# A change to a kernel

A Trainium2 kernel in Tile for eight cores. Each change is traced through the code before it is run; then its result is given, and at the end why.

## The inputs

From the reference program:

~~~python
D_MODEL = 1024
BATCH = 1
SEQ = 4096
DEPTH = 1
CHUNK = 64
MEM_LEN = 256
D_MIX = D_MODEL
HEAD_DIM = 64
SSM_WIDTH = D_MIX // 2
SSM_HEADS = SSM_WIDTH // HEAD_DIM
SSM_GROUPS = 2
SSM_STATE = 128
CONV_WIDTH = 4
CONV_DIM = SSM_WIDTH + 2 * SSM_GROUPS * SSM_STATE
SSM_IN = CONV_DIM + SSM_WIDTH + SSM_HEADS
RWKV_WIDTH = D_MIX // 4
RWKV_HEADS = RWKV_WIDTH // HEAD_DIM
DECAY_LORA = 64
AAA_LORA = 64
RWKV_IN = 4 * RWKV_WIDTH + DECAY_LORA + AAA_LORA
XATTN_WIDTH = D_MIX - SSM_WIDTH - RWKV_WIDTH
XATTN_HEADS = XATTN_WIDTH // HEAD_DIM
XATTN_IN = 2 * XATTN_WIDTH
IN_WIDTH = SSM_IN + RWKV_IN + XATTN_IN
NORM_EPS = 1e-6
LNX_EPS = 64e-5
L2_EPS = 1e-12
kernel_name = "hymba_ssd_rwkv7_memxattn_trunk"
_first_inputs = setup_float32
_narrow_inputs = setup_float32
~~~

The reference program's inputs, by name, type and shape, before any split over the cores:

~~~text
x: bfloat16 [1, 4096, 1024]
mem: bfloat16 [1, 256, 1024]
mem_norm_w: bfloat16 [1024]
w_mem_kv: bfloat16 [1024, 512]
pre_norm_w: bfloat16 [1, 1024]
w_in: bfloat16 [1, 1024, 3208]
conv_w: bfloat16 [1, 4, 1024]
conv_b: bfloat16 [1, 1024]
dt_bias: bfloat16 [1, 8]
a_log: bfloat16 [1, 8]
d_skip: bfloat16 [1, 8]
ssm_norm_w: bfloat16 [1, 512]
shift_mu: bfloat16 [1, 1152]
w0: bfloat16 [1, 256]
w2: bfloat16 [1, 64, 256]
a0: bfloat16 [1, 256]
a2: bfloat16 [1, 64, 256]
k_k: bfloat16 [1, 256]
k_a: bfloat16 [1, 256]
r_k: bfloat16 [1, 4, 64]
lnx_w: bfloat16 [1, 256]
lnx_b: bfloat16 [1, 256]
w_out: bfloat16 [1, 1024, 1024]
post_norm_w: bfloat16 [1, 1024]
~~~

## The kernel

This version passes the check below. Parts that the changes do not touch are left out, as marked.

~~~python
import numpy as np
import concourse.bass as bass
import concourse.tile as tile
from concourse import mybir
from concourse.libnrt import CoreAddress, get_dma_mask_from_physical, logical_to_physical_core_id
F32 = mybir.dt.float32
BF = mybir.dt.bfloat16
AF = mybir.ActivationFunctionType
OP = mybir.AluOpType
AX = mybir.AxisListType
T = 512
NT = 4
D = 1024
KC = 8
CX, CB, CC, CZ, CDT = 0, 512, 768, 1024, 1536
CR = 1544
CK, CV, CG, CL = CR + 256, CR + 512, CR + 768, CR + 1024
CQ = CR + 1152
CXG = CQ + 256
IN_W = 3208
GROUPS = [list(range(8))]
def input_shard_spec():
    return {}
def kernel(tc, ins, outs):
    nc = tc.nc
    V, S, G, PE, SP = nc.vector, nc.scalar, nc.gpsimd, nc.tensor, nc.sync
# ... lines 27 to 34 left out
    SU = (si < ti).astype(np.float32)
    U = (si <= ti).astype(np.float32)
    SL = (si > ti).astype(np.float32)
# ... lines 38 to 51 left out
        def __init__(self, eng, fixed, rate):
            self.eng, self.fixed, self.rate, self.t = eng, fixed, rate, 0.0
        def __getattr__(self, name):
            fn = getattr(self.eng, name)
            def call(*a, **k):
                o = k.get("out", a[0] if a else None)
                try:
                    n = 1
                    for d in o.shape[1:]:
                        n *= d
                    self.t += self.fixed + n * self.rate
                except (AttributeError, TypeError):
                    pass
                return fn(*a, **k)
            return call
    V = Meter(nc.vector, 65.0, 0.8)
    S = Meter(nc.scalar, 90.0, 0.85)
    def evac(dst, src, scale=None):
        lag = V.t - S.t
        if abs(lag) > 3000:
            V.t = S.t = 0.0
            V.t = 3000.0 if lag > 0 else 0.0
            S.t = 3000.0 if lag < 0 else 0.0
        if S.t <= V.t:
            S.activation(dst, src, AF.Copy)
        else:
            V.tensor_copy(out=dst, in_=src)
    from contextlib import ExitStack
    with ExitStack() as es:
        cp = es.enter_context(tc.sbuf_pool(name="const", bufs=1))
        wp = es.enter_context(tc.sbuf_pool(name="work", bufs=2))
        pp = es.enter_context(tc.psum_pool(name="ps", bufs=6))
        tp = es.enter_context(tc.psum_pool(name="tp", bufs=2))
        def ps():
            return pp.tile([128, 512], F32, name="ps", tag="ps")
        def tps():
            return tp.tile([128, 1024], BF, name="tps", tag="tps")
        def b1024(name):
            return wp.tile([128, D], BF, name=name, tag="b1024", bufs=5)
        def b512(name):
            return wp.tile([128, 512], BF, name=name, tag="b512", bufs=5)
        def f512(name):
            return wp.tile([128, 512], F32, name=name, tag="f512", bufs=2)
        x2 = x[0]
        def load_x(i):
            t = b1024("xrow")
            SP.dma_start(out=t[:], in_=x2[bass.ds(pid * 512 + i * 128, 128), :])
            return t
        cb = cp.tile([128, 8 * 128], BF, name="cb")
        pn = cp.tile([8, 128], BF, name="pn")
        xh = b1024("xh")
        tabt = cp.tile([128, 80], F32, name="tabt")
        cft = cp.tile([128, 256], F32, name="cft")
# ... lines 105 to 110 left out
        ident = cb[:, 0:128]
# ... lines 112 to 119 left out
        prow = cp.tile([128, 128], BF, name="prow")
        V.memset(prow[:], 0.0)
        r0 = 0
        PR = {}
        def prow_load(names, eng):
            nonlocal r0, prow
            for nm, n in names:
                fl = ins[nm][:]
                while len(fl.shape) > 1:
                    fl = fl.flatten_outer_dims() if len(fl.shape) > 2 else fl.rearrange("a b -> (a b)")
                eng.dma_start(out=prow[r0 % 128:r0 % 128 + n, :], in_=fl.rearrange("(n p) -> n p", p=128))
                PR[nm] = r0
                r0 += n
        prow_load([("shift_mu", 9), ("k_k", 2), ("k_a", 2), ("w0", 2), ("a0", 2), ("r_k", 2)], SP)
        win = ins["w_in"][0].rearrange("(c p) n -> p c n", p=128)
        wR = cp.tile([128, KC, CL - CDT], BF, name="wR", tag="W1")
        w3 = cp.tile([128, KC, 1152], BF, name="w3", tag="W3")
        wC = cp.tile([128, KC, 1024], BF, name="wC", tag="sC")
        wkv = cp.tile([128, KC, 512], BF, name="wkv", tag="sK")
# ... lines 139 to 141 left out
        prow = prow2 = cp.tile([128, 128], BF, name="prow2")
# ... lines 143 to 145 left out
        def bcast_row(name, n, src, eng):
            t = cp.tile([128, n], BF, name=name)
            eng.dma_start(out=t[:], in_=src.partition_broadcast(128))
            return t
        def vec(nm):
            fl = ins[nm]
            return fl[0] if len(fl.shape) == 2 else fl[:]
        w2p = cp.tile([128, 256], BF, name="w2p")
        a2p = cp.tile([128, 256], BF, name="a2p")
# ... lines 155 to 165 left out
        for i in range(2):
            mrow = cp.tile([128, D], BF, name=f"mrow{i}", tag=f"mq{i}")
# ... lines 168 to 174 left out
        def wcol(c, col, n=128):
            if col >= CL:
                return w3[:, c, col - CL:col - CL + n]
            if col >= CDT:
                return wR[:, c, col - CDT:col - CDT + n]
            if col >= CZ:
                return w3[:, c, 640 + col - CZ:640 + col - CZ + n]
            return wC[:, c, col:col + n]
        dp = cp.tile([128, 64], F32, name="dp")
        V.memset(dp[:, 40:41], 1e-6)
        V.memset(dp[:, 43:44], 1.0)
        EPS, ONE = dp[:, 40:41], dp[:, 43:44]
        def rsqrt_act(dst, src, scale, bias):
            t = wp.tile([128, 16], F32, name="rsq_t", tag="rsq_t")
            n, np_ = src.shape[-1], src.shape[0]
            S.activation(t[0:np_, 0:n], src, AF.Ln, bias=bias, scale=scale)
            S.activation(dst, t[0:np_, 0:n], AF.Exp, scale=-0.5)
        I32 = mybir.dt.int32
        def rsqrt_dve(dst, src, scale, bias):
            n = src.shape[-1]
            t = wp.tile([128, 64], F32, name="nwt", tag="nwt", bufs=3)
            v, y, w = t[:, 0:n], t[:, 16:16 + n], t[:, 32:32 + n]
            V.tensor_scalar(v, src, scale, bias, OP.mult, OP.add)
            V.tensor_scalar(w.bitcast(I32), v.bitcast(I32), 1, None, OP.arith_shift_right)
            V.tensor_scalar(y.bitcast(I32), w.bitcast(I32), -1, 0x5F3759DF, OP.mult, OP.add)
            for k in range(2):
                V.scalar_tensor_tensor(w, y, -0.5, y, OP.mult, OP.mult)
                V.tensor_tensor(w, w, v, OP.mult)
                V.scalar_tensor_tensor(dst if k == 1 else y, w, 1.5, y, OP.add, OP.mult)
        HO = 4
        hT = cp.tile([128, KC, HO + T], BF, name="hT", tag="sH")
        junk = cp.tile([128, D], BF, name="junk")
        def norm_T(src, npart, pw, dst, mask=None, dve=False, sq_dve=False):
            if sq_dve:
                junk2 = wp.tile([128, D], BF, name="junk2", tag="xs", bufs=2)
            ss = wp.tile([128, 1], F32, name="ss", tag="ss")
            if sq_dve:
                V.scalar_tensor_tensor(junk2[0:npart, :], src, 1.0, src, OP.mult, OP.mult, accum_out=ss[0:npart, :])
            else:
                S.activation(junk[0:npart, :], src, AF.Square, accum_out=ss[0:npart, :])
            rs = wp.tile([128, 1], F32, name="rs", tag="rs")
            if dve:
                rsqrt_dve(rs[:], ss[:], 1.0 / D, 1e-6)
            else:
                rsqrt_act(rs[0:npart, :], ss[0:npart, :], 1.0 / D, EPS[0:npart, :])
            if mask is not None:
                V.tensor_tensor(rs[0:npart, :], rs[0:npart, :], mask[0:npart, :], OP.mult)
            xs = wp.tile([128, D], BF, name="xs", tag="xs", bufs=2)
            V.tensor_scalar(xs[0:npart, :], src, rs[0:npart, :], None, OP.mult)
            t = tps()
            for c in range(KC):
                PE.transpose(t[:, c * 128:c * 128 + npart], xs[0:npart, c * 128:(c + 1) * 128], ident[0:npart, 0:npart])
            V.tensor_tensor(dst, t[:].rearrange("p (c q) -> p c q", c=KC)[:, :, 0:npart],
                            pw.unsqueeze(2).to_broadcast([128, KC, npart]), OP.mult)
        warm = ps()
        def warmup(n):
            for _ in range(n):
                PE.matmul(warm[:], lhsT=ident, rhs=cb[:, 0:512], start=True, stop=True)
# ... lines 233 to 235 left out
        prn = cp.tile([128, 8], F32, name="prn")
        V.tensor_copy(out=prn[:], in_=ptp[:, 0:8])
# ... lines 238 to 243 left out
        par = cp.tile([128, 192], F32, name="par")
        V.tensor_copy(out=par[:, 0:32], in_=ptp[:, 0:32])
        def P1(nm, i):
            return par[:, PR[nm] + i:PR[nm] + i + 1]
        def PN(nm, a, b):
            return par[:, PR[nm] + a:PR[nm] + b]
        mu2 = cp.tile([128, 9, 2], F32, name="mu2")
        V.tensor_scalar(mu2[:, :, 0], PN("shift_mu", 0, 9), -1.0, 1.0, OP.mult, OP.add)
        V.tensor_copy(out=mu2[:, :, 1], in_=PN("shift_mu", 0, 9))
# ... lines 253 to 257 left out
        hcw = cp.tile([128, 40], F32, name="hcw")
        NDVE = 3
        def params2():
            ptp2 = tps()
            PE.transpose(ptp2[:, 0:64], prow2[0:64, :], ident[0:64, 0:64])
            V.tensor_copy(out=par[:, 128:192], in_=ptp2[:, 0:64])
            V.tensor_scalar(dp[:, 27:29], PN("lnx_b", 0, 2), 0.5, None, OP.mult)
            V.tensor_scalar(hcw[:], PN("conv_w", 0, 40), 0.5, None, OP.mult)
        def proj(col):
            p = ps()
            for c in range(KC):
                PE.matmul(p[:], lhsT=wcol(c, col), rhs=hT[:, c, HO:HO + T], start=(c == 0), stop=(c == KC - 1))
            return p
        rt = {"r0": (CR, 0), "r1": (CR + 128, 1), "k0": (CK, 2), "k1": (CK + 128, 3), "v0": (CV, 4),
              "v1": (CV + 128, 5), "g0": (CG, 6), "g1": (CG + 128, 7), "lat": (CL, 8)}
        halcs = cp.tile([128, 8, 4], BF, name="halcs")
        halrs = cp.tile([128, 9], BF, name="halrs")
# ... lines 275 to 288 left out
        def rP(nm):
            col, f = rt[nm]
            p = proj(col)
            A1 = b512("A1")
            A2 = wp.tile([128, 2 + T], BF, name="A2", tag="Ur", bufs=3)
            S.activation(A1[:], p[:], AF.Copy, scale=mu2[:, f, 0:1])
            S.activation(A2[:, 2:2 + T], p[:], AF.Copy, scale=mu2[:, f, 1:2])
            G.tensor_copy(out=A2[:, 1:2], in_=halrs[:, f:f + 1])
            return A1, A2
        def rS(st, dst, eng=None):
            A1, A2 = st
            (eng or V).tensor_tensor(dst[:], A1[:], A2[:, 1:1 + T], OP.add)
            return dst
        KE = cp.tile([128, 4, T], BF, name="KE", tag="sY")
        NE = cp.tile([128, 4, T], BF, name="NE", tag="sE")
        kk = [KE[:, 0, :], KE[:, 1, :]]
        kb = [KE[:, 2, :], KE[:, 3, :]]
        sm = cp.tile([128, 16, 32], F32, name="sm")
        u_, au, e1, l1, dt_, dA, acs, eacs, dte, nacs, tot, a8 = [sm[:, k, :] for k in range(12)]
        etot = sm[:, 12, :]
        dAh = cp.tile([128, 2, 32], BF, name="dAh")
        def b8(t8):
            return t8.unsqueeze(1).to_broadcast([128, 4, 8])
        def v48(t):
            return t.rearrange("p (i h) -> p i h", i=4)
        def dt_mm():
# ... lines 315 to 324 left out
            S.activation(a8[:, 0:8], alog[:], AF.Exp)
            V.tensor_scalar(a8[:, 0:8], a8[:, 0:8], -1.0, None, OP.mult)
            V.tensor_tensor(v48(dA), v48(dt_), b8(a8[:, 0:8]), OP.mult)
            V.tensor_copy(out=dAh[:, 0, :], in_=dA)
            V.tensor_tensor(dAh[:, 1, :], dA, dAh[:, 0, :], OP.subtract)
            V.tensor_tensor(dA, dAh[:, 0, :], dAh[:, 1, :], OP.add)
        def dt_cum():
            acp = ps()
            PE.matmul(acp[:, 0:32], lhsT=triu, rhs=dA, start=True, stop=True)
            PE.matmul(acp[:, 32:64], lhsT=ones32, rhs=dA, start=True, stop=True)
            V.tensor_copy(out=acs, in_=acp[:, 0:32])
            V.tensor_scalar(nacs, acp[:, 0:32], -1.0, None, OP.mult)
            V.tensor_copy(out=tot, in_=acp[:, 32:64])
            S.activation(eacs, acs, AF.Exp)
            V.tensor_tensor(dte, tot, acs, OP.subtract)
            S.activation(dte, dte, AF.Exp)
            V.tensor_tensor(dte, dte, dt_, OP.mult)
            S.activation(etot, tot, AF.Exp)
        def k_shift(f, st):
            rS(st, KE[:, 2 + f])
            sq = b512("sq")
            S.activation(sq[:], kb[f], AF.Square, scale=dp[:, 9 + f:10 + f])
            return sq
        def k_norm(f, sq):
            n2 = ps()
            PE.matmul(n2[:], lhsT=bdm, rhs=sq[:], start=True, stop=True)
            ln = f512("lnk")
            V.tensor_scalar(ln[:], n2[:], 1e-18, None, OP.max)
            S.activation(ln[:], ln[:], AF.Ln)
            ri = b512("rik")
            S.activation(ri[:], ln[:], AF.Exp, scale=-0.5)
            V.scalar_tensor_tensor(kk[f], kb[f], dp[:, 9 + f:10 + f], ri[:], OP.mult, OP.mult)
# ... lines 357 to 366 left out
        tl = cp.tile([128, T], BF, name="tl", tag="tl")
# ... lines 368 to 370 left out
        rst = cp.tile([128, T], BF, name="rst", tag="rst")
        G.memset(rst[:], 1.0)
        G.memset(rst[:].rearrange("p (i t) -> p i t", i=NT)[:, :, 0:1], 0.0)
        EM = float(-np.exp(-0.5) * 0.5)
        Dc, km, BT, KT = [], [], [], []
        epall = cp.tile([128, 2, NT, 130], BF, name="epall", tag="ep")
        Epos = [epall[:, 0], epall[:, 1]]
        bon = cp.tile([128, 16], F32, name="bon")
        AZ = cp.tile([128, 2, NT, 2, 2, 128], BF, name="AZ")
        for f in range(2):
            G.memset(AZ[0:64, f, :, 1, :, :], 0.0)
            G.memset(AZ[64:128, f, :, 0, :, :], 0.0)
        HP = [slice(0, 64), slice(64, 128)]
        def decay():
            F2 = range(2)
# ... lines 386 to 392 left out
            for f in F2:
                t = f512("thw")
                S.activation(t[:], wps[f][:], AF.Tanh, bias=dp[:, 15 + f:16 + f], scale=0.5)
                V.tensor_scalar(t[:], t[:], EM, EM, OP.mult, OP.add)
                th.append(t)
            for f in F2:
                t = b512("tha")
                S.activation(t[:], aps[f][:], AF.Tanh, bias=dp[:, 17 + f:18 + f], scale=0.5)
                tha.append(t)
                p_ = wp.tile([128, 512], F32, name="pc", tag="pc", bufs=2)
                V.tensor_tensor_scan(p_[:], rst[:], th[f][:], 0.0, OP.mult, OP.add)
                pc.append(p_)
            for f in F2:
                S.activation(NE[:, f, :], pc[f][:], AF.Exp, scale=-1.0)
                b_ = cp.tile([128, T], BF, name=f"bt{f}", tag=f"bt{f}")
                V.tensor_scalar(b_[:], tha[f][:], -0.5, -0.5, OP.mult, OP.add)
                V.tensor_tensor(b_[:], b_[:], kk[f], OP.mult)
                bt.append(b_)
            for f in F2:
                ep = Epos[f]
                G.memset(ep[:, :, 1:2], 1.0)
                S.activation(ep[:, :, 2:130], pc[f][:].rearrange("p (i t) -> p i t", i=NT), AF.Exp)
                V.tensor_tensor(bt[f][:], bt[f][:], NE[:, f, :], OP.mult)
                BT.append(bt[f])
            for f in F2:
                for h in range(2):
                    V.tensor_tensor(AZ[HP[h], f, :, h, 0, :], kk[f][HP[h], :].rearrange("p (i t) -> p i t", i=NT),
                                    Epos[f][HP[h], :, 1:129], OP.mult)
            for f in F2:
                kmo = cp.tile([128, T], BF, name=f"km{f}", tag=f"km{f}")
                V.tensor_scalar(kmo[:], tha[f][:], dp[:, 11 + f:12 + f], dp[:, 13 + f:14 + f], OP.mult, OP.add)
                V.tensor_tensor(kmo[:], kmo[:], kb[f], OP.mult)
                km.append(kmo)
                kt = cp.tile([128, T], BF, name=f"kt{f}", tag=f"kt{f}")
                V.tensor_tensor(kt[:], kmo[:], NE[:, f, :], OP.mult)
                KT.append(kt)
                dc = cp.tile([128, NT], F32, name=f"dc{f}")
                S.activation(dc[:], pc[f][:].rearrange("p (i t) -> p i t", i=NT)[:, :, 127], AF.Exp)
                Dc.append(dc)
        def r_fin(f, st):
            rb = NE[:, 2 + f, :]
            rS(st, rb)
            for h in range(2):
                (V if h else G).tensor_tensor(AZ[HP[h], f, :, h, 1, :], rb[HP[h], :].rearrange("p (i t) -> p i t", i=NT),
                                              Epos[f][HP[h], :, 2:130], OP.mult)
        def r_prod(f):
            rb = NE[:, 2 + f, :]
            pr = b512("prod")
            V.scalar_tensor_tensor(pr[:], rb, P1("r_k", f), km[f][:], OP.mult, OP.mult)
            return pr
        def bonus(f, pr):
            pb = ps()
            for i in range(NT):
                for h in range(2):
                    PE.matmul(pb[:, i * 2 + h:i * 2 + h + 1], lhsT=pr[:, i * 128:(i + 1) * 128],
                              rhs=bdm[:, h * 64:h * 64 + 1], start=True, stop=True)
            V.tensor_scalar(bon[:].rearrange("p (i f h) -> p i f h", i=NT, f=2)[:, :, f, :],
                            pb[:, 0:8].rearrange("p (i h) -> p i h", i=NT), 0.5, None, OP.mult)
        vT = cp.tile([128, 2, T], BF, name="vT", tag="sV")
        def v_fin(f, st):
            rS(st, vT[:, f])
        def gate(p, dst):
            th = b512("thg")
            S.activation(th[:], p[:], AF.Tanh, scale=0.5)
            V.scalar_tensor_tensor(dst, th[:], 1.0, p[:], OP.add, OP.mult)
        rg = cp.tile([128, 2, T], BF, name="rg")
# ... lines 459 to 469 left out
        halos([], range(8))
        def late_a():
            params2()
            yield
            gate(rS(stg0, b512("gs0"), G), rg[:, 0, :])
            yield
            gate(rS(stg1, b512("gs1"), G), rg[:, 1, :])
            yield
            for f in range(2):
                bonus(f, r_prod(f))
                yield
        yloc = cp.tile([128, NT, 256], BF, name="yloc")
        vtok = cp.tile([128, NT, 256], BF, name="vtok")
        QT = cp.tile([128, NT, 2, 128], BF, name="QT")
        QGt = cp.tile([128, NT, 2, 128], BF, name="QGt", tag="ep")
        GX = cp.tile([128, NT + 1, 2, 256], BF, name="GX")
# ... lines 486 to 488 left out
        def zv(ap, f, h):
            return ap.rearrange("p (f k h d) -> p f k h d", f=2, k=2, h=2)[:, f, :, h, :]
        def unit(i):
# ... lines 492 to 497 left out
            tk = wp.tile([128, 512], BF, name="tk", tag="tk", bufs=2)
# ... lines 499 to 503 left out
            vc = wp.tile([128, 256], BF, name="vc", tag="vc", bufs=2)
# ... lines 505 to 508 left out
            for f in range(2):
# ... lines 510 to 512 left out
                m1 = wp.tile([128, 512], BF, name="m1", tag="m1", bufs=4)
# ... lines 514 to 519 left out
                m2 = wp.tile([128, 512], BF, name="m2", tag="m2", bufs=4)
# ... lines 521 to 523 left out
            M = wp.tile([128, 4, 128], BF, name="Mc", tag="Mc", bufs=4)
            V.tensor_tensor(M[:], p3[:].rearrange("p (u t) -> p u t", u=4), sl4, OP.mult)
            MT = [m1s[u // 2][:, (u % 2) * 256:(u % 2) * 256 + 128] for u in range(4)]
# ... lines 527 to 533 left out
            zb = wp.tile([128, 512], BF, name="zb", tag="zb", bufs=4)
            evac(zb[:], z[:])
            yield
            for lev in range(7):
# ... lines 538 to 553 left out
                zb = wp.tile([128, 512], BF, name="zb", tag="zb", bufs=4)
# ... lines 555 to 558 left out
                if lev < 6:
                    MT2 = wp.tile([128, 4, 128], BF, name="MTc", tag="MTc", bufs=4)
                    evac(MT2[:].rearrange("p u t -> p (u t)"), pmt[:])
                    if lev < 5:
                        M2 = wp.tile([128, 4, 128], BF, name="Mc", tag="Mc", bufs=4)
                        evac(M2[:].rearrange("p u t -> p (u t)"), pm[:])
                        M = M2
                    MT = [MT2[:, u, :] for u in range(4)]
                yield
            W = [zb[:, f * 256:f * 256 + 128] for f in range(2)]
            U_ = [zb[:, f * 256 + 128:f * 256 + 256] for f in range(2)]
# ... lines 570 to 577 left out
            gh = wp.tile([128, 4, 128], BF, name="gh", tag="gh", bufs=2)
# ... lines 579 to 607 left out
        cv = cp.tile([128, 8, T], BF, name="cv", tag="cv")
        xs2 = cp.tile([128, 2, NT, 512], BF, name="xs2", tag="sK")
        xtok, Sst = xs2[:, 0], xs2[:, 1]
        btok = cp.tile([128, NT, 256], BF, name="btok")
        dskb = cp.tile([128, 8, 64], BF, name="dskb", tag="tl")
        sx = cp.tile([128, 528], BF, name="sx", tag="rst")
        def hb8(t, i):
            return t[:, i * 8:(i + 1) * 8].unsqueeze(2).to_broadcast([128, 8, 64])
        def v88(a):
            return a.rearrange("p (h d) -> p h d", h=8)
        gath = {}
        def cP(f):
            p = proj(f * 128)
            Uc = wp.tile([128, HO + T], BF, name="Uc", tag="Uc", bufs=2)
            evac(Uc[:, HO:HO + T], p[:])
            G.tensor_copy(out=Uc[:, 1:4], in_=halcs[:, f, 0:3])
            if f < NDVE:
                return Uc, None
            dcv = wp.tile([128, 4, 128], BF, name="dcv", tag="dcv", bufs=2)
            cw = par[:, PR["conv_w"]:PR["conv_w"] + 32].rearrange("p (j f) -> p j f", j=4)[:, :, f]
            G.tensor_tensor(dcv[:], hident.unsqueeze(1).to_broadcast([128, 4, 128]), cw.unsqueeze(2).to_broadcast([128, 4, 128]), OP.mult)
            return Uc, dcv
        def cS(f, st):
            Uc, dcv = st
            if dcv is None:
                q = wp.tile([128, 512], F32, name="cacc", tag="pc", bufs=2)
# ... lines 634 to 648 left out
        gat = cp.tile([128, 8 * 1040], BF, name="gat", tag="W1")
        xall = gat[:, 0:4096].rearrange("p (r f) -> p r f", r=8)
        sall = gat[:, 4096:8320].rearrange("p (r f) -> p r f", r=8)
        def ssm_conv():
            order = [4, 5, 0, 1, 2, 3, 6, 7]
            st = cP(order[0])
            yield
            for n in range(8):
                nx = cP(order[n + 1]) if n < 7 else None
                yield
                cS(order[n], st)
                st = nx
                yield
                if n == 6:
                    for i in range(NT):
                        t = tps()
                        sl = slice(i * 128, (i + 1) * 128)
                        for f in range(6):
                            PE.transpose(t[:, f * 128:(f + 1) * 128], cv[:, f, sl], ident)
                        S.activation(xtok[:, i, :], t[:, 0:512], AF.Copy)
                        V.tensor_copy(out=btok[:, i, :], in_=t[:, 512:768])
                        yield
            G.tensor_copy(out=dskb[:], in_=dsk[:].unsqueeze(2).to_broadcast([128, 8, 64]))
            for i in range(NT):
                xw = b512("xw")
                V.tensor_tensor(v88(xw[:]), v88(xtok[:, i, :]), hb8(dte, i), OP.mult)
                p = ps()
                for g in range(2):
                    PE.matmul(p[:, g * 256:(g + 1) * 256], lhsT=btok[:, i, g * 128:(g + 1) * 128], rhs=xw[:, g * 256:(g + 1) * 256],
                              start=True, stop=True)
                if i == 0:
                    evac(Sst[:, 0, :], p[:])
                else:
                    tm = f512("stm")
                    G.tensor_tensor(v88(tm[:]), v88(Sst[:, i - 1, :]), hb8(etot, i), OP.mult)
                    V.tensor_tensor(Sst[:, i, :], p[:], tm[:], OP.add)
                yield
            V.tensor_copy(out=sx[:, 0:512], in_=Sst[:, NT - 1, :])
            tot2 = wp.tile([128, 16], F32, name="tot2")
            V.tensor_tensor(tot2[:, 0:8], tot[:, 0:8], tot[:, 8:16], OP.add)
            V.tensor_tensor(tot2[:, 8:16], tot[:, 16:24], tot[:, 24:32], OP.add)
            V.tensor_tensor(tot2[:, 0:8], tot2[:, 0:8], tot2[:, 8:16], OP.add)
            V.tensor_copy(out=sx[:, 512:520], in_=tot2[:, 0:8])
            V.tensor_tensor(sx[:, 520:528], tot2[:, 0:8], sx[:, 512:520], OP.subtract)
            with tc.collective(replica_groups=GROUPS, shared_outs=[gat[:]], sems=1) as cc:
                cc.remote_dma_broadcast_einops(sall, sx[:], remote_sem=cc.sems[0], repeat="R p f -> S p R f")
                cc.wait_inc(cc.sems[0], 16, acquire=[sall])
            yield
        zs = cp.tile([128, NT, 512], BF, name="zs", tag="sE")
        def zproj():
            for i in range(NT):
                p = ps()
                for c in range(KC):
                    PE.matmul(p[:], lhsT=hT[:, c, HO + i * 128:HO + (i + 1) * 128], rhs=wcol(c, CZ, 512), start=(c == 0), stop=(c == KC - 1))
                gate(p, zs[:, i, :])
                yield
        ydx = cp.tile([128, NT, 512], BF, name="ydx", tag="sY")
        def ssd(i):
            sl = slice(i * 128, (i + 1) * 128)
            dm = wp.tile([128, 8, 128], BF, name="dm", tag="b1024", bufs=5)
            for hg in range(2):
                p = ps()
                PE.matmul(p[:].rearrange("p (u t) -> p u t", u=4), lhsT=ident, rhs=neg4, start=True, stop=False)
                for h4 in range(4):
                    h = hg * 4 + h4
                    for k in range(2):
                        PE.matmul(p[:, h4 * 128:(h4 + 1) * 128],
                                  lhsT=dAh[:, k, i * 8 + h:i * 8 + h + 1].to_broadcast([128, 128]),
                                  rhs=cb[:, 256:384], start=False, stop=(h4 == 3 and k == 1))
                for h4 in range(4):
                    h = hg * 4 + h4
                    S.activation(dm[:, h, :], p[:, h4 * 128:(h4 + 1) * 128], AF.Exp, bias=nacs[:, i * 8 + h:i * 8 + h + 1])
                yield
            pg = ps()
            for g in range(2):
                PE.matmul(pg[:, g * 128:(g + 1) * 128], lhsT=cv[:, 4 + g, sl], rhs=cv[:, 6 + g, sl], start=True, stop=True)
            gs = wp.tile([128, 2, 128], BF, name="gs", tag="gs")
            V.tensor_copy(out=gs[:].rearrange("p g q -> p (g q)"), in_=pg[:, 0:256])
            for g in range(2):
                V.tensor_tensor(dm[:, g * 4:(g + 1) * 4, :], dm[:, g * 4:(g + 1) * 4, :],
                                gs[:, g, :].unsqueeze(1).to_broadcast([128, 4, 128]), OP.mult)
            xdt = b512("xdt")
            G.tensor_tensor(v88(xdt[:]), v88(xtok[:, i, :]), hb8(dt_, i), OP.mult)
            xd = b512("xd")
            G.tensor_tensor(xd[:], xtok[:, i, :], dskb[:].rearrange("p h d -> p (h d)"), OP.mult)
            yield
            py = ps()
            for h in range(8):
                PE.matmul(py[:, h * 64:(h + 1) * 64], lhsT=dm[:, h, :], rhs=xdt[:, h * 64:(h + 1) * 64], start=True, stop=True)
            V.tensor_tensor(ydx[:, i, :], py[:], xd[:], OP.add)
            yield
        mT = cp.tile([128, KC, 256], BF, name="mT", tag="sB2")
        ktz = cp.tile([128, 2, 2, 256], BF, name="ktz")
        vz = cp.tile([128, 2, 4, 128], BF, name="vz")
        xg = cp.tile([128, 2, T], BF, name="xg", tag="mq0")
        qT = cp.tile([128, 2, T], BF, name="qT", tag="mq1")
        yT = cp.tile([128, KC, T], BF, name="yT", tag="sH")
        def memkv():
            G.memset(ktz[0:64, :, 1, :], 0.0)
            G.memset(ktz[64:128, :, 0, :], 0.0)
            G.memset(vz[:], 0.0)
            for i in range(2):
                norm_T(mrows[i][:], 128, PN("mem_norm_w", 0, 8), mT[:, :, i * 128:(i + 1) * 128], dve=True)
                yield
            for f in range(2):
                p = ps()
                for c in range(KC):
                    PE.matmul(p[:, 0:256], lhsT=wkv[:, c, f * 128:(f + 1) * 128], rhs=mT[:, c, :], start=(c == 0), stop=(c == KC - 1))
                V.tensor_scalar(ktz[0:64, f, 0, :], p[0:64, 0:256], 0.125, None, OP.mult)
                S.activation(ktz[64:128, f, 1, :], p[64:128, 0:256], AF.Copy, scale=0.125)
                yield
            for mi in range(2):
                p = ps()
                for c in range(KC):
                    PE.matmul(p[:, 0:256], lhsT=mT[:, c, mi * 128:(mi + 1) * 128], rhs=wkv[:, c, 256:512], start=(c == 0), stop=(c == KC - 1))
                vzv = vz[:, mi].rearrange("p (f h) (k d) -> p f h k d", f=2, k=2)
                for h in range(2):
                    evac(vzv[:, :, h, h, :], p[:, 0:256].rearrange("p (f h d) -> p f h d", f=2, h=2)[:, :, h, :])
                yield
        def qgproj():
            for f in range(2):
                p = proj(CQ + f * 128)
                evac(qT[:, f, :], p[:])
                yield
            for f in range(2):
                p = proj(CXG + f * 128)
                gate(p, xg[:, f, :])
                yield
        def xattn(i):
            sl = slice(i * 128, (i + 1) * 128)
            rsum = wp.tile([128, 4], F32, name="rsum", tag="rsum")
            nmx = wp.tile([128, 4], F32, name="nmx", tag="nmx")
            pm = wp.tile([128, 4, 256], BF, name="pmt", tag="b1024", bufs=5)
            for f in range(2):
                p = ps()
                PE.matmul(p[:], lhsT=qT[:, f, sl], rhs=ktz[:, f].rearrange("p h m -> p (h m)"), start=True, stop=True)
                V.tensor_reduce(nmx[:, f * 2:f * 2 + 2], p[:].rearrange("p (h m) -> p h m", h=2), AX.X, OP.max, negate=True)
                for h in range(2):
                    hh = f * 2 + h
                    S.activation(pm[:, hh, :], p[:, h * 256:(h + 1) * 256], AF.Exp, bias=nmx[:, hh:hh + 1],
                                 accum_out=rsum[:, hh:hh + 1])
            yield
            V.tensor_scalar(rsum[:], rsum[:], 2.0, None, OP.mult)
            V.reciprocal(rsum[:], rsum[:])
            for hh in range(4):
                G.tensor_scalar(pm[:, hh, :], pm[:, hh, :], rsum[:, hh:hh + 1], None, OP.mult)
            yield
            t = tps()
            for hh in range(4):
                for mi in range(2):
                    PE.transpose(t[:, (mi * 4 + hh) * 128:(mi * 4 + hh + 1) * 128], pm[:, hh, mi * 128:(mi + 1) * 128], ident)
            pT = wp.tile([128, 2, 4, 128], BF, name="pT", tag="b1024", bufs=5)
            evac(pT[:].rearrange("p m h q -> p (m h q)"), t[:])
            yield
            p = ps()
            for f in range(2):
                n = 0
                for h in range(2):
                    for mi in range(2):
                        PE.matmul(p[:, f * 128:(f + 1) * 128], lhsT=vz[:, mi, f * 2 + h, :], rhs=pT[:, mi, f * 2 + h, :], start=(n == 0), stop=(n == 3))
                        n += 1
            V.tensor_tensor(yT[:, 6:8, sl], p[:, 0:256].rearrange("p (f t) -> p f t", f=2), xg[:, :, sl], OP.mult)
            yield
        def run(mains, fill, ratio):
            mains = list(mains)
            acc = 0.0
            while mains:
                for m in list(mains):
                    try:
                        next(m)
                    except StopIteration:
                        mains.remove(m)
                    acc += ratio
                    while acc >= 1 and fill:
                        acc -= 1
                        try:
                            next(fill[0])
                        except StopIteration:
                            fill.pop(0)
        def drain(fill):
            for g_ in fill:
                for _ in g_:
                    pass
        fill = [late_a(), memkv(), ssm_conv(), ssd(0), ssd(1), ssd(2), ssd(3), zproj(), qgproj()]
        run([unit(0), unit(1)], fill, 0.7)
        run([unit(2), unit(3)], fill, 0.7)
        xm = cp.tile([128, 2, 256], BF, name="xm", tag="km1")
        tg = tps()
        for f in range(2):
            PE.transpose(tg[:, f * 128:(f + 1) * 128], GX[:, NT, f, 0:128], ident)
        V.tensor_copy(out=xm[:, :, 0:128], in_=tg[:, 0:256].rearrange("p (f g) -> p f g", f=2))
        G.tensor_copy(out=xm[:, :, 128:256], in_=GX[:, NT, :, 128:256])
# ... lines 841 to 843 left out
        wo = cp.tile([128, KC, D], BF, name="wo", tag="sC")
        SP.dma_start(out=wo[:], in_=ins["w_out"][0].rearrange("(c p) n -> p c n", p=128))
        xres = []
        lws = cp.tile([128, 8, 8], F32, name="lws")
        cume = cp.tile([128, NT, 8], F32, name="cume")
        Sb0 = cp.tile([128, 512], BF, name="Sb0", tag="km0")
        Sbs = [Sb0[:]] + [Sst[:, i, :] for i in range(NT - 1)]
        def ssm_prefix():
            totall_ = wp.tile([128, 8, 8], F32, name="totall")
            V.tensor_tensor(totall_[:], sall[:, :, 512:520], sall[:, :, 520:528], OP.add)
            lw_ = f512("lw")
            lw = lw_[:].rearrange("p (i h j) -> p i h j", i=8, h=8)
            G.tensor_tensor(lw, totall_[:].rearrange("p j h -> p h j").unsqueeze(1).to_broadcast([128, 8, 8, 8]),
                            tabt[:, 0:64].rearrange("p (i j) -> p i j", i=8).unsqueeze(2).to_broadcast([128, 8, 8, 8]), OP.mult)
            V.tensor_reduce(lws[:].rearrange("p i h -> p (i h)"), lw.rearrange("p i h j -> p (i h) j"), AX.X, OP.add)
            V.tensor_tensor(lws[:], lws[:], tabt[:, 64:72].unsqueeze(2).to_broadcast([128, 8, 8]), OP.add)
            S.activation(lws[:], lws[:], AF.Exp)
            yield
            for i in range(7):
                eng = V if i % 2 else G
                eng.tensor_tensor(v88(sall[:, i, 0:512]), v88(sall[:, i, 0:512]), lws[:, i, :].unsqueeze(2).to_broadcast([128, 8, 64]), OP.mult)
            yield
            pS = ps()
            for i in range(7):
                PE.matmul(pS[:], lhsT=ident, rhs=sall[:, i, 0:512], start=(i == 0), stop=(i == 6))
            Sin = f512("Sin")
            V.tensor_copy(out=Sin[:], in_=pS[:])
            V.tensor_copy(out=Sb0[:], in_=Sin[:])
            V.tensor_copy(out=cume[:, 0, :], in_=etot[:, 0:8])
            yield
            for i in range(1, NT):
                if i > 1:
                    V.tensor_tensor(cume[:, i - 1, :], cume[:, i - 2, :], etot[:, (i - 1) * 8:i * 8], OP.mult)
                tm = b512("stm2")
                V.tensor_tensor(v88(tm[:]), v88(Sb0[:]), cume[:, i - 1, :].unsqueeze(2).to_broadcast([128, 8, 64]), OP.mult)
                G.tensor_tensor(Sbs[i], tm[:], Sst[:, i - 1, :], OP.add)
                yield
        def wo_scale():
            for c in range(4):
                G.tensor_scalar(wo[:, c, :], wo[:, c, :], P1("ssm_norm_w", c), None, OP.mult)
                yield
        ssg = cp.tile([128, NT, 2], F32, name="ssg")
        rgg = cp.tile([128, NT, 2], F32, name="rgg")
        def ssm_fin(ii):
            ys = []
            for i in ii:
                sl = slice(i * 128, (i + 1) * 128)
                po = ps()
                for g in range(2):
                    PE.matmul(po[:, g * 256:(g + 1) * 256], lhsT=cv[:, 6 + g, sl], rhs=Sbs[i][:, g * 256:(g + 1) * 256], start=True, stop=True)
                y1 = b512("y1")
                ys.append(y1)
                V.tensor_tensor(v88(y1[:]), v88(po[:]), hb8(eacs, i), OP.mult)
                V.tensor_tensor(y1[:], y1[:], ydx[:, i, :], OP.add)
                G.tensor_tensor(y1[:], y1[:], zs[:, i, :], OP.mult)
                for g in range(2):
                    S.activation(junk[:, 0:256], y1[:, g * 256:(g + 1) * 256], AF.Square, accum_out=ssg[:, i, g:g + 1])
                yield
            a, b = ii[0], ii[-1] + 1
            rsqrt_dve(rgg[:, a:b, :].rearrange("p i g -> p (i g)"), ssg[:, a:b, :].rearrange("p i g -> p (i g)"), 1.0 / 256, 4e-6)
            for i, y1 in zip(ii, ys):
                sl = slice(i * 128, (i + 1) * 128)
                for g in range(2):
                    V.tensor_scalar(y1[:, g * 256:(g + 1) * 256], y1[:, g * 256:(g + 1) * 256], rgg[:, i, g:g + 1], None, OP.mult)
                t = tps()
                for f in range(4):
                    PE.transpose(t[:, f * 128:(f + 1) * 128], y1[:, f * 128:(f + 1) * 128], ident)
                evac(yT[:, 0:4, sl], t[:, 0:512].rearrange("p (f q) -> p f q", f=4))
                yield
        bv = cp.tile([128, NT, 256], BF, name="bv", tag="sV")
        lnw2 = cp.tile([128, 256], BF, name="lnw2")
        xpre = cp.tile([128, 8, 256], BF, name="xpre", tag="sB2")
        Xin = cp.tile([128, 256], BF, name="Xin")
        def rwkv_pre():
            V.tensor_scalar(lnw2[:], lnxw[:], 0.5, None, OP.mult)
            p = ps()
            for f in range(2):
                for i in range(NT):
                    PE.matmul(p[:, i * 128:(i + 1) * 128], lhsT=GX[:, i, f, 0:128], rhs=QT[:, i, f, :], start=True, stop=True)
                evac(QGt[:, :, f, :], p[:].rearrange("p (i t) -> p i t", i=NT))
                if f == 0:
                    p = ps()
            yield
            G.tensor_tensor(bv[:].rearrange("p i (h d) -> p (i h) d", d=64), vtok[:].rearrange("p i (h d) -> p (i h) d", d=64),
                            bon[:].unsqueeze(2).to_broadcast([128, 16, 64]), OP.mult)
            yield
        def rwkv_prefix():
            G.memset(xpre[:, 0, :], 0.0)
            V.tensor_copy(out=xpre[:, 1, :].rearrange("p (f v) -> p f v", f=2), in_=xall[:, 0, :].rearrange("p (f g) -> p f g", f=2)[:, :, 128:256])
            for i in range(1, 7):
                p = ps()
                for f in range(2):
                    PE.matmul(p[:, f * 128:(f + 1) * 128], lhsT=xall[:, i, f * 256:f * 256 + 128], rhs=xpre[:, i, f * 128:(f + 1) * 128],
                              start=True, stop=True)
                V.tensor_tensor(xpre[:, i + 1, :].rearrange("p (f v) -> p f v", f=2), p[:, 0:256].rearrange("p (f v) -> p f v", f=2),
                                xall[:, i, :].rearrange("p (f g) -> p f g", f=2)[:, :, 128:256], OP.add)
                yield
            V.tensor_copy(out=Xin[:], in_=xpre[:].rearrange("p r v -> p (r v)")[:, bass.ds(pid * 256, 256)])
            yield
        def rwkv_fin(ii):
            p = ps()
            n = len(ii)
            first = True
            for k, i in enumerate(ii):
                for f in range(2):
                    o = k * 256 + f * 128
                    PE.matmul(p[:, o:o + 128], lhsT=QT[:, i, f, :], rhs=GX[:, i, f, 128:256], start=first, stop=False)
                    first = False
                    PE.matmul(p[:, o:o + 128], lhsT=QGt[:, i, f, :], rhs=Xin[:, f * 128:(f + 1) * 128], start=False, stop=False)
                PE.matmul(p[:, k * 256:(k + 1) * 256], lhsT=ident, rhs=yloc[:, i, :], start=False, stop=(k == n - 1))
            sq = f512("ysq")
            S.activation(sq[:, 0:n * 256], p[:, 0:n * 256], AF.Square)
            st = wp.tile([128, 2, 8], F32, name="lst", tag="lst")
            V.tensor_reduce(st[:, 0, 0:4 * n], sq[:, 0:n * 256].rearrange("p (h d) -> p h d", d=64), AX.X, OP.add)
            rsqrt_dve(st[:, 1, 0:4 * n], st[:, 0, 0:4 * n], 1.0 / 64, 64e-5)
            yield
            yb = b512("yb")
            V.tensor_tensor(yb[:, 0:n * 256].rearrange("p (h d) -> p h d", d=64), p[:, 0:n * 256].rearrange("p (h d) -> p h d", d=64),
                            st[:, 1, 0:4 * n].unsqueeze(2).to_broadcast([128, 4 * n, 64]), OP.mult)
            V.tensor_tensor(yb[:, 0:n * 256].rearrange("p (i d) -> p i d", i=n), yb[:, 0:n * 256].rearrange("p (i d) -> p i d", i=n),
                            lnw2[:].unsqueeze(1).to_broadcast([128, n, 256]), OP.mult)
            V.tensor_tensor(yb[:, 0:n * 256], yb[:, 0:n * 256], bv[:, ii[0]:ii[0] + n, :].rearrange("p i d -> p (i d)"), OP.add)
            yield
            t = tps()
            for f in range(2):
                for k in range(n):
                    PE.transpose(t[:, f * 256 + k * 128:f * 256 + (k + 1) * 128], yb[:, k * 256 + f * 128:k * 256 + (f + 1) * 128], ident)
            a = ii[0] * 128
            for f in range(2):
                V.scalar_tensor_tensor(yT[:, 4 + f, a:a + n * 128], t[:, f * 256:f * 256 + n * 128], dp[:, 27 + f:28 + f],
                                       rg[:, f, a:a + n * 128], OP.add, OP.mult)
            yield
        out4 = out[0].rearrange("(r i p) d -> i p r d", r=8, i=NT)
        recv = [nc.dram_tensor(f"recv{i}", [8, 128, D], BF, kind="Internal") for i in range(NT)]
        fins = {}
        def outp(i):
            sl = slice(i * 128, (i + 1) * 128)
            pos = [ps(), ps()]
            ss = wp.tile([128, 2], F32, name="ssf", tag="ssf")
            s1 = wp.tile([128, 2], F32, name="s1f", tag="s1f")
            for n in range(2):
                for c in [6, 7, 0, 1, 2, 3, 4, 5]:
                    PE.matmul(pos[n][:], lhsT=yT[:, c, sl], rhs=wo[:, c, n * 512:(n + 1) * 512], start=(c == 6), stop=(c == 5))
                S.activation(junk[:, 0:512], pos[n][:], AF.Square, accum_out=ss[:, n:n + 1])
            V.tensor_tensor(s1[:, 0:1], ss[:, 0:1], ss[:, 1:2], OP.add)
            rsqrt_dve(s1[:, 1:2], s1[:, 0:1], 1.0 / D, 1e-6)
            yield
            fin = xres[i]
            fins[i] = fin
            for n in range(2):
                hs = slice(n * 512, (n + 1) * 512)
                o1 = b512("o1")
                S.activation(o1[:], pos[n][:], AF.Copy, scale=s1[:, 1:2])
                V.tensor_tensor(o1[:], o1[:], postw[:, hs], OP.mult)
                V.tensor_tensor(fin[:, hs], o1[:], fin[:, hs], OP.add)
            yield
        def chain(*gs):
            for g_ in gs:
                yield from g_
        def steps(gen, n):
            for _ in range(n):
                next(gen, None)
        rest = chain(*fill)
        steps(rest, 2)
        run([rwkv_pre(), wo_scale()], [rest], 1.0)
        steps(rest, 4)
        run([rest, rwkv_prefix(), ssm_prefix()], [], 0)
        xres = [load_x(i) for i in range(NT)]
        run([rwkv_fin([0, 1]), ssm_fin([0, 1]), xattn(0), xattn(1)], [], 0)
        run([chain(outp(0), outp(1)), rwkv_fin([2, 3]), ssm_fin([2, 3]), xattn(2), xattn(3)], [], 0)
        run([outp(2), outp(3)], [], 0)
        rsb = {2: cp.tile([128, 8, D], BF, name="rv2", tag="W3"), 3: cp.tile([128, 8, D], BF, name="rv3", tag="W1")}
        def slot(i, r):
            return rsb[i][:, r, :] if i in rsb else recv[i][r]
        def whole(i):
            return rsb[i][:, 1:8, :] if i in rsb else recv[i][1:8, :, :]
# ... lines 1020 to 1039 left out
~~~

## The check

Each version is built for the chip and then run in the instruction-level simulator with its race detector on. The run must end, and the outputs must be finite and agree with the reference within bounds. A version can fail by a data race, a semaphore race, a deadlock, NaN or inf, wrong values, a read of memory that it has not written, or a refusal by the build. The simulator fills memory that was never written with NaN and refuses most reads of bytes that still belong to an earlier tile. Tile gives a tile its slot at its first write; tiles of one tag take their slots in the order in which the code first writes them, while other ready work may be reordered; a deadlock over slots is found when the kernel is built. The race detector takes semaphore waits and drains, with what follows from them, as order. Queue order serves between TensorE's matmuls and transposes, except in the row-tile case below; on another engine it does not order a compute instruction's write after an earlier compute instruction's read, whatever the distance. It also counts as data races, when nothing orders them, two engines on one PSUM bank and 32-partition quadrant, reads included; two matmuls from different row tiles of one tiling mode into one bank and quadrant; and two Pool instructions in which different Q7 cores both read or both write the same 16 partitions, the cores being counted from each operand's start partition. A wait on an engine's compute instruction covers its earlier compute instructions. Most reads of SBUF or PSUM bytes last written under another tensor's name are refused, padding included.

## Change 1, to the kernel above

~~~diff
--- before.py
+++ after.py
@@ -376,7 +376,7 @@
         epall = cp.tile([128, 2, NT, 130], BF, name="epall", tag="ep")
         Epos = [epall[:, 0], epall[:, 1]]
         bon = cp.tile([128, 16], F32, name="bon")
-        AZ = cp.tile([128, 2, NT, 2, 2, 128], BF, name="AZ")
+        AZ = cp.tile([128, 2, NT, 2, 2, 128], BF, name="AZ", tag="AZ")
         for f in range(2):
             G.memset(AZ[0:64, f, :, 1, :, :], 0.0)
             G.memset(AZ[64:128, f, :, 0, :, :], 0.0)
@@ -739,14 +739,13 @@
             yield
         mT = cp.tile([128, KC, 256], BF, name="mT", tag="sB2")
         ktz = cp.tile([128, 2, 2, 256], BF, name="ktz")
-        vz = cp.tile([128, 2, 4, 128], BF, name="vz")
+        vz = cp.tile([128, 2, 256], BF, name="vz")
         xg = cp.tile([128, 2, T], BF, name="xg", tag="mq0")
         qT = cp.tile([128, 2, T], BF, name="qT", tag="mq1")
-        yT = cp.tile([128, KC, T], BF, name="yT", tag="sH")
+        yT = cp.tile([128, KC, T], BF, name="yT", tag="AZ")
         def memkv():
             G.memset(ktz[0:64, :, 1, :], 0.0)
             G.memset(ktz[64:128, :, 0, :], 0.0)
-            G.memset(vz[:], 0.0)
             for i in range(2):
                 norm_T(mrows[i][:], 128, PN("mem_norm_w", 0, 8), mT[:, :, i * 128:(i + 1) * 128], dve=True)
                 yield
@@ -761,9 +760,7 @@
                 p = ps()
                 for c in range(KC):
                     PE.matmul(p[:, 0:256], lhsT=mT[:, c, mi * 128:(mi + 1) * 128], rhs=wkv[:, c, 256:512], start=(c == 0), stop=(c == KC - 1))
-                vzv = vz[:, mi].rearrange("p (f h) (k d) -> p f h k d", f=2, k=2)
-                for h in range(2):
-                    evac(vzv[:, :, h, h, :], p[:, 0:256].rearrange("p (f h d) -> p f h d", f=2, h=2)[:, :, h, :])
+                evac(vz[:, mi, :], p[:, 0:256])
                 yield
         def qgproj():
             for f in range(2):
@@ -790,9 +787,6 @@
             yield
             V.tensor_scalar(rsum[:], rsum[:], 2.0, None, OP.mult)
             V.reciprocal(rsum[:], rsum[:])
-            for hh in range(4):
-                G.tensor_scalar(pm[:, hh, :], pm[:, hh, :], rsum[:, hh:hh + 1], None, OP.mult)
-            yield
             t = tps()
             for hh in range(4):
                 for mi in range(2):
@@ -801,13 +795,17 @@
             evac(pT[:].rearrange("p m h q -> p (m h q)"), t[:])
             yield
             p = ps()
-            for f in range(2):
-                n = 0
-                for h in range(2):
-                    for mi in range(2):
-                        PE.matmul(p[:, f * 128:(f + 1) * 128], lhsT=vz[:, mi, f * 2 + h, :], rhs=pT[:, mi, f * 2 + h, :], start=(n == 0), stop=(n == 3))
-                        n += 1
-            V.tensor_tensor(yT[:, 6:8, sl], p[:, 0:256].rearrange("p (f t) -> p f t", f=2), xg[:, :, sl], OP.mult)
+            for hh in range(4):
+                for mi in range(2):
+                    PE.matmul(p[:, hh * 64:(hh + 1) * 64], lhsT=pT[:, mi, hh, :], rhs=vz[:, mi, hh * 64:(hh + 1) * 64], start=(mi == 0), stop=(mi == 1))
+            ob = wp.tile([128, 256], BF, name="ob", tag="ob", bufs=2)
+            V.tensor_tensor(ob[:].rearrange("p (h d) -> p h d", h=4), p[:, 0:256].rearrange("p (h d) -> p h d", h=4),
+                            rsum[:].unsqueeze(2).to_broadcast([128, 4, 64]), OP.mult)
+            yield
+            t = tps()
+            for f in range(2):
+                PE.transpose(t[:, f * 128:(f + 1) * 128], ob[:, f * 128:(f + 1) * 128], ident)
+            V.tensor_tensor(yT[:, 6:8, sl], t[:, 0:256].rearrange("p (f t) -> p f t", f=2), xg[:, :, sl], OP.mult)
             yield
         def run(mains, fill, ratio):
             mains = list(mains)
@@ -829,9 +827,27 @@
             for g_ in fill:
                 for _ in g_:
                     pass
-        fill = [late_a(), memkv(), ssm_conv(), ssd(0), ssd(1), ssd(2), ssd(3), zproj(), qgproj()]
-        run([unit(0), unit(1)], fill, 0.7)
-        run([unit(2), unit(3)], fill, 0.7)
+        fill = [late_a(), memkv(), ssm_conv(), ssd(0), ssd(1), ssd(2), ssd(3), zproj()]
+        def stagger(units, lag, fill, ratio):
+            live, n, acc = [], 0, 0.0
+            todo = list(units)
+            while todo or live:
+                if todo and (not live or (len(live) < 2 and live[0][1] >= lag)):
+                    live.append([todo.pop(0), 0])
+                for m in list(live):
+                    try:
+                        next(m[0])
+                        m[1] += 1
+                    except StopIteration:
+                        live.remove(m)
+                    acc += ratio
+                    while acc >= 1 and fill:
+                        acc -= 1
+                        try:
+                            next(fill[0])
+                        except StopIteration:
+                            fill.pop(0)
+        stagger([unit(i) for i in range(NT)], 6, fill, 0.8)
         xm = cp.tile([128, 2, 256], BF, name="xm", tag="km1")
         tg = tps()
         for f in range(2):
@@ -895,7 +911,7 @@
                 ys.append(y1)
                 V.tensor_tensor(v88(y1[:]), v88(po[:]), hb8(eacs, i), OP.mult)
                 V.tensor_tensor(y1[:], y1[:], ydx[:, i, :], OP.add)
-                G.tensor_tensor(y1[:], y1[:], zs[:, i, :], OP.mult)
+                V.tensor_tensor(y1[:], y1[:], zs[:, i, :], OP.mult)
                 for g in range(2):
                     S.activation(junk[:, 0:256], y1[:, g * 256:(g + 1) * 256], AF.Square, accum_out=ssg[:, i, g:g + 1])
                 yield
@@ -1004,13 +1020,13 @@
             for _ in range(n):
                 next(gen, None)
         rest = chain(*fill)
+        xat = chain(qgproj(), xattn(0), xattn(1), xattn(2), xattn(3))
         steps(rest, 2)
         run([rwkv_pre(), wo_scale()], [rest], 1.0)
-        steps(rest, 4)
-        run([rest, rwkv_prefix(), ssm_prefix()], [], 0)
+        run([rest, xat, chain(iter([None] * 3), rwkv_prefix()), chain(iter([None] * 2), ssm_prefix())], [], 0)
         xres = [load_x(i) for i in range(NT)]
-        run([rwkv_fin([0, 1]), ssm_fin([0, 1]), xattn(0), xattn(1)], [], 0)
-        run([chain(outp(0), outp(1)), rwkv_fin([2, 3]), ssm_fin([2, 3]), xattn(2), xattn(3)], [], 0)
+        run([rwkv_fin([0, 1]), ssm_fin([0, 1])], [], 0)
+        run([chain(outp(0), outp(1)), rwkv_fin([2, 3]), ssm_fin([2, 3])], [], 0)
         run([outp(2), outp(3)], [], 0)
         rsb = {2: cp.tile([128, 8, D], BF, name="rv2", tag="W3"), 3: cp.tile([128, 8, D], BF, name="rv3", tag="W1")}
         def slot(i, r):
~~~

### Trace

1. Hunks in order.
 - `AZ` gets `tag="AZ"`.
 - `vz` shrinks to `[128, 2, 256]`. `yT` moves from tag `sH` to tag `AZ`. The `vz` memset goes.
 - `memkv` evacuates V once per `mi`.
 - `xattn` loses the Pool normalisation and one yield.
 - `xattn` swaps the matmul operands, adds `ob` (bufs=2), adds a transpose through `tps`, and scales by `rsum` at the end.
 - `qgproj` leaves `fill`, and `stagger` replaces two `run` calls.
 - The `zs` product moves from Pool to VectorE.
 - `xat` is a new main; `steps(rest, 4)` goes, the prefixes get delays, and the xattn mains go.

2. Tag `AZ`. Sizes per partition are 2*4*2*2*128*2 = 8192 bytes for `AZ` and 8*512*2 = 8192 for `yT`, so the slot does not grow. `hT` keeps `sH`, 8*516*2 = 8256 bytes. Is `AZ` still needed when `yT` is first written? The printed writers are `decay` and `r_fin`; no printed line of `xattn`, `rwkv_pre` or the later stages names `AZ`. The readers in `unit` are left out, but every unit is driven to its end by `while todo or live`, before `xat` is even built. The first `yT` write, `V.tensor_tensor(yT[:, 6:8, sl], ...)`, is traced after that, and Tile makes it wait for the release.

3. Does the move of `qgproj` break on `hT`? `proj` reads `hT[:, c, HO:HO + T]` during the last mixed run. In the old layout `yT` would have displaced `hT`; now `sH` has only `hT` among the printed tiles. The weights are `wcol(c, CQ + f*128)`: CQ - CL = 128 and CXG - CL = 384, so columns 128 to 639 of `w3`. The next tenant of `W3`, `rv2`, is written after all the runs. `gat` displaces `wR`, not `w3`. The read is live.

4. `vz` bytes. `evac(vz[:, mi, :], p[:, 0:256])` writes all 256 columns for mi = 0 and 1, so the missing memset leaves no gap. Column order of `p` is f*128 + h*64 + d = hh*64 + d, which is what `vz[:, mi, hh * 64:(hh + 1) * 64]` reads. Space: `vz` falls from 2048 to 1024 bytes and `ob` adds 2*512; the sum is unchanged.

5. The new product. `lhsT=pT[:, mi, hh, :]` is [m, q] and rhs is [m, 64], so `p` holds [q, hh*64 + d], summed over the two halves of memory. Flags: hh=0 runs mi 0 (start), mi 1 (stop), then hh=1 starts in the same bank. Per the Trainium skill's PSUM page, a first matmul clears bits over the whole 2 KiB bank, not data. Is a group open when that happens? The `mi` loop is innermost, so each group is complete before the next start; finished sums stay. All matmuls use the full array, one row tile.

6. Normalisation. The query is now on partitions, so `rsum[:, hh]` is a per-partition factor, and `rsum[:].unsqueeze(2).to_broadcast([128, 4, 64])` applies head hh to its 64 columns. The factor 2, compensating `gate`, stays in `rsum` and is applied once. `pm` is at most 1 after the max shift, so bf16 holds it well. Rounding differs slightly from before, nothing more.

7. Transposes. `ob[:, f * 128:(f + 1) * 128]` gives partition h*64 + d, columns q. The old layout put head h of `f` at the same partitions through the (k d) view, and `xg[:, f]` comes from `proj(CXG + f*128)`, in the same order. `t` is bf16 like `ob`, with even aligned runs of 128, the case the skill says lands at its own addresses. VectorE reads one PSUM input in each new op, with the other in SBUF. The Pool engine gets no PSUM operand.

8. `stagger`, by hand. Trip 1: `live` empty, unit 0 added and stepped; trips 2 to 6 bring its count to 6. Trip 7: `live[0][1] >= 6`, unit 1 joins. Unit 2 joins only when fewer than two live and unit 1 has at least 6 steps; if unit 1 has fewer, the loop keeps stepping it, so no spin. Does any unit run ahead of its predecessor? Always later by about six steps, whereas before the second unit of each pair was one turn behind. Two units at most are live: two `m1` and `m2` each against bufs=4, `tk`, `vc`, `gh` one each against 2, `zb`, `Mc` and `MTc` old plus new each against 4. No tag is oversubscribed by the printed allocations. `unit` is partly left out, so its other PSUM lifetimes are not judged.

9. How far has `fill` come? Does `ssm_prefix` read `sall` before the collective is traced? Needed: `late_a` 6 calls (5 yields and the end), `memkv` 7, and `ssm_conv` 1 + 16 + 4 + 4 + 1 = 26 calls through the collective: 39. Printed yields in `unit` are at least 8, hence 9 calls each, 36 in all, times 0.8 = 28 fill calls at the least. Then `steps(rest, 2)` gives 2, `rwkv_pre` (3 calls) and `wo_scale` (5) give 8: 38. In the last mixed run `rest` is first in each round and `ssm_prefix` has two empty turns, so `rest` has three more calls before its first line: 41. That reaches 39 even at the minimum; hidden yields can only add.

10. The same count for `wo` on `sC`: `wC` is last read by the cP at n=6, the 14th call of `ssm_conv`, 27 in total, against at least 28 before the `wo` DMA. `memkv` ends at call 13, ahead of `xpre` on `sB2` and of `qT`/`xg` on `mq1`/`mq0`. `rwkv_prefix` reads `xall`; lines 841 to 843, before the prefix, are left out.

11. Slots in the mixed run. `b1024`: `dm` of one `ssd`, `pm` and `pT` make three of 5; the four `xrow` tiles come after, when the xattns are fully traced, so they wait only on earlier work. `b512`: `xdt`, `xd`, one `thg`, one `stm2`: four of 5, each used up by instructions that need no later `b512` tile. `tps`: in `xattn` the first `t` is emptied into `pT` before the second is written. `rsum` has two slots with the xattns in series. `ps`: every printed user in this run finishes with its tile before yielding. No cycle appears.

12. `V.tensor_tensor(y1[:], y1[:], zs[:, i, :], OP.mult)`: bf16 SBUF operands, all from partition 0, legal on VectorE; Tile supplies the same-engine waits. `zs` and `ydx` are complete because `rest` ends before `ssm_fin`. All `yT` chunks are written before `outp`: 6 and 7 in the mixed run, 0 to 5 by `ssm_fin` and `rwkv_fin`. `chain(iter([None] * 3), ...)` works with `yield from`.

13. No step ended in a fault. The riskiest new access is the early `sall` read in `ssm_prefix`, closed by the two empty turns plus the call count in step 9; next is `yT` on `AZ`, closed by `while todo or live`. What stays open is the hidden part of `unit` under the staggered order. The forecast is a pass.

Verdict before the run: it passes the check (chance of passing: 84 in 100).

### Result

The version passed the check.

## Why change 1 passed

A near version read memory that it had not written, or went out of bounds:

~~~text
concourse.bass_interp.WorkerFailure: Worker process crashed during simulation: 1 (exit code 1), 2 (exit code 1), 3 (exit code 1), 4 (exit code 1), 5 (exit code 1), 7 (exit code 1), 8 (exit code 1)
Worker 1 raised RuntimeError: Attempt to read data for sbuf tensor qT_772 (id: 126) accessed memory that's potentially conflicting with
- mrow1_168 (line 167, id: 26)
(The other workers' errors are in this exception's `raised`, and on stderr.)
~~~

From that version to this one:

~~~diff
--- before.py
+++ after.py
@@ -828,5 +828,5 @@
                 for _ in g_:
                     pass
-        fill = [late_a(), memkv(), ssm_conv(), ssd(0), ssd(1), ssd(2), ssd(3), zproj(), qgproj()]
+        fill = [late_a(), memkv(), ssm_conv(), ssd(0), ssd(1), ssd(2), ssd(3), zproj()]
         def stagger(units, lag, fill, ratio):
             live, n, acc = [], 0, 0.0
@@ -1021,5 +1021,5 @@
                 next(gen, None)
         rest = chain(*fill)
-        xat = chain(xattn(0), xattn(1), xattn(2), xattn(3))
+        xat = chain(qgproj(), xattn(0), xattn(1), xattn(2), xattn(3))
         steps(rest, 2)
         run([rwkv_pre(), wo_scale()], [rest], 1.0)
~~~

The place where the near version broke is the first read of `qT`. `xattn(0)` opens with `PE.matmul(p[:], lhsT=qT[:, f, sl], ...)`, and change 1 starts it alongside `rest` in `run([rest, xat, ...])`. `qT` shares tag `mq1` with `mrow1`, so until `qgproj` writes `qT` those bytes belong to `mrow1`. The line that keeps it right is `xat = chain(qgproj(), xattn(0), ...)`: `chain` exhausts `qgproj`, which evacuates both halves of `qT` and gates both halves of `xg`, before `xattn(0)` takes its first step.

The near version left `qgproj()` last in `fill`, hence last in `rest`, behind whatever was left of `ssm_conv`, the `ssd` generators and `zproj`. `xat` was stepped second in the first round, so `xattn(0)` was traced before any write of `qT`. The message names exactly this: `qT_772` read over `mrow1_168`.

The kernel before the change was protected because `run([rest, ...])` ended, `qgproj` included, before the xattn generators started. The rule comes from the check and the code: a tile owns its slot from its first write, and the order in which the generators are stepped fixes whether that write precedes the read.

On a chip. No chip run of this version is shown, and a pass in the simulator leaves that open.

The trace in hindsight. The forecast was right. No single step decided it: steps 9 and 10 count how far the generators have come, and step 10 places `memkv`'s reads before `qT` displaces `mq1`. The order of `qgproj` before `xattn`, the point the near version broke, was never tested as a question; step 12 only notes that `chain` works. Recounted: step 2 is false where it gives `decay` and `r_fin` as the printed writers of `AZ`, since the two `G.memset` lines under its allocation write it too; they are traced before the units, so its conclusion stands. In step 8 the lag of about six steps is a minimum: unit 2 also has to wait until unit 0 has ended. Steps 8 to 10 meet the left-out part of `unit`: step 8 goes by the printed allocations, and steps 9 and 10 take the printed yields as a minimum. The pass settles the doubt about the staggered units' tiles and PSUM use, in the simulator.

To carry over. When a consumer generator is moved to run alongside the chain that holds its producer, step both by hand and check that every shared tile, above all one on a reused tag, is written before the consumer's first read.
